# A change to a kernel

A Trainium2 kernel in raw Bass. Each change is traced through the code before it is run; then its result is given, and at the end why.

## The inputs

From the reference program:

~~~python
D_MODEL = 1024
BATCH = 1
SEQ = 512
DEPTH = 1
MIX_WIDTH = D_MODEL
GMLP_WIDTH = MIX_WIDTH // 2
RWKV_WIDTH = MIX_WIDTH - GMLP_WIDTH
HEAD_DIM = 64
GMLP_HEADS = GMLP_WIDTH // HEAD_DIM
RWKV_HEADS = RWKV_WIDTH // HEAD_DIM
CHUNK = 128
DECAY_LORA = 32
ICLR_LORA = 32
GATE_LORA = 96
RWKV_PROJ = 3 * RWKV_WIDTH + DECAY_LORA + ICLR_LORA + GATE_LORA
IN_WIDTH = 2 * GMLP_WIDTH + RWKV_PROJ
N_GROUPS = 4
EXPERTS_PER_GROUP = 8
N_EXPERTS = N_GROUPS * EXPERTS_PER_GROUP
TOP_K = 2
EXPERT_HIDDEN = 512
MOE_BLOCK = 128
RMS_EPS = 1e-6
LN_EPS = 1e-5
GN_EPS = 64e-5
DEPTH_2 = 2
PLE_DIM = 256
N_EVEN = (DEPTH_2 + 1) // 2
N_ODD = DEPTH_2 // 2
SSD_HEADS = 16
SSD_HEAD_DIM = 64
SSD_INNER = SSD_HEADS * SSD_HEAD_DIM
SSD_GROUPS = 2
SSD_HPG = SSD_HEADS // SSD_GROUPS
SSD_STATE = 128
SSD_CONV = 4
SSD_CHUNK = 128
SSD_XBC = SSD_INNER + 2 * SSD_GROUPS * SSD_STATE
SC_DIM = 1024
SC_CONV = 3
MIX_IN = SSD_INNER + SSD_XBC + SSD_HEADS + 3 * SC_DIM
MIX_OUT = SSD_INNER + SC_DIM
def setup_inputs(seed=0):
    out = dict(first_inputs(seed))
    for name, value in second_inputs(seed + 1).items():
        if name != "x":
            out[name + "_2"] = value
    return out
def setup_inputs(seed=0):
    import zlib
    import numpy as np
    out = dict(_drawn_inputs(seed))
    spreads = {}
    factors = {'ada_b': 4.974,
     'norm1_g': 3.462,
     'gmlp_ln_w': 7.621,
     'gmlp_ln_b': 29.05,
     'gmlp_bs': 3.46,
     'rwkv_w2': 6.962,
     'rwkv_a0': 2.727,
     'rwkv_k_k': 26.138,
     'rwkv_k_a': 5.449,
     'rwkv_gn_w': 27.071,
     'rwkv_gn_b': 46.335,
     'norm2_g': 3.524,
     'router_group_b': 8.0,
     'router_expert_b': 22.628,
     'ssd_conv_b_2': 8.0,
     'ssd_d_2': 4.399,
     'ssd_norm_w_2': 29.595,
     'b_qkv_2': 8.0,
     'attn_sinks_2': 8.0,
     'b_o_2': 5.052,
     'b_ple_gate_2': 8.0}
    for name, (base, spread) in spreads.items():
        noise = np.random.default_rng([zlib.crc32(name.encode()), seed]).standard_normal(out[name].shape)
        drawn = base * np.exp(spread * noise) if base else spread * noise
        out[name] = jnp.asarray(drawn.astype(out[name].dtype))
    for name, factor in factors.items():
        out[name] = (out[name] * factor).astype(out[name].dtype)
    return out
~~~

## The kernel

This version passes the check below. Parts that the changes do not touch are left out, as marked.

~~~python
from contextlib import ExitStack
import numpy as np
import concourse.bass as bass
from concourse import mybir
ALU = mybir.AluOpType
ACT = mybir.ActivationFunctionType
AX = mybir.AxisListType
F32 = mybir.dt.float32
I32 = mybir.dt.int32
F32R = mybir.dt.float32r
P = 128
SEQ = 512
# ... lines 13 to 15 left out
HD = 64
# ... lines 17 to 19 left out
UNIT = 2048
N_EXP = 32
# ... lines 22 to 24 left out
PAIRS = N_EXP // 2
LOW_ROWS = 64
# ... lines 27 to 30 left out
MAX_OVER = 2 * SEQ // (LOW_ROWS + 1)
OVER_STEPS = -(-(SEQ - LOW_ROWS) // P)
SBUF_AT = 16512
# ... lines 34 to 41 left out
QUARTER = UNIT // 4
PLAIN_GU = 2
S_AT = 2 * UNIT
FAST_AT = 3 * UNIT
A_AT = ((4 * UNIT, 8 * UNIT - 6 * QUARTER), (FAST_AT, 8 * UNIT - 6 * QUARTER))
# ... lines 47 to 49 left out
Q_CHANNELS = np.array([h * HD + d for h in Q_HEADS for d in range(HD)])
def chan(v):
    v = np.asarray(v).reshape(-1)
    n = -(-v.size // P)
    out = np.zeros((n * P,), v.dtype)
    out[: v.size] = v
    return out.reshape(n, P).T
def every(v):
    v = np.asarray(v).reshape(-1)
    return np.broadcast_to(v, (P, v.size))
def rows(w, k0, nk, cols):
    w = np.asarray(w)[k0 * P:(k0 + nk) * P][:, cols]
    return w.reshape(nk, P, -1).transpose(1, 0, 2)
def quarters(first, second, columns):
    return np.stack([rows(w, k0, 4, columns) for w, k0 in ((second, 0), (second, 4), (first, 0), (first, 4))], 1)
# ... lines 65 to 74 left out
] + [
    ("conv_w", 48, lambda a: np.concatenate([chan(a["ssd_conv_w_2"][0][t]) for t in range(4)], 1)),
    ("conv_b", 12, lambda a: chan(a["ssd_conv_b_2"][0])),
    ("sc_w", 24, lambda a: np.concatenate([chan(a["sc_conv_w_2"][0][t]) for t in range(3)], 1)),
    ("d_skip", 8, lambda a: chan(np.repeat(np.asarray(a["ssd_d_2"][0]), HD))),
# ... lines 80 to 83 left out
    ("b_q", 8, lambda a: chan(np.asarray(a["b_qkv_2"][0])[Q_CHANNELS])),
    ("b_k", 2, lambda a: chan(a["b_qkv_2"][0][1024:1280])),
    ("b_o", 8, lambda a: chan(a["b_o_2"][0])), ("b_ple", 16, lambda a: chan(a["b_ple_gate_2"])),
    ("router_w", 288, lambda a: np.concatenate(
        [rows(a["router_group_w"][0], 0, 8, slice(None)), rows(a["router_expert_w"][0], 0, 8, slice(None))], 2)),
    ("router_b", 36, lambda a: every(np.concatenate([a["router_group_b"][0], a["router_expert_b"][0]]))),
    ("b_v", 256, lambda a: every(a["b_qkv_2"][0][1280:1536])),
    ("sinks", 16, lambda a: every(np.asarray(a["attn_sinks_2"][0])[Q_HEADS])),
# ... lines 92 to 99 left out
def gm1(a):
    ws = np.asarray(a["gmlp_ws"][0]).transpose(2, 0, 1).reshape(P, 1024)
    return np.concatenate([ws, every(a["gmlp_ln_w"][0]), every(a["gmlp_ln_b"][0])], 1)
def gm2(a):
    out = np.zeros((P, 4, 512), np.float32)
    bs = np.asarray(a["gmlp_bs"][0])
# ... lines 106 to 108 left out
    out[0:32, 1] = np.asarray(a["rwkv_w2"][0])
    out[32:64, 1] = np.asarray(a["rwkv_a2"][0])
    out[:, 2] = every(a["rwkv_gn_w"][0])
    out[0:96, 3] = np.asarray(a["rwkv_g2"][0])
    return out.reshape(P, UNIT)
def moe_units(a):
# ... lines 115 to 122 stand in the diff
        plan.append((group, nk, nc, fill))
    def mat(group, key, layer, columns, k0=0, nk=KT):
        n = len(range(*columns.indices(1 << 20))) if isinstance(columns, slice) else len(columns)
        unit(group, nk, n, lambda a: rows(a[key][layer], k0, nk, columns))
# ... lines 127 to 144 left out
    for j in range(8):
        mat(("sc_ch", j), "w_in_mix_2", 0,
            np.r_[3600 + P * j:3728 + P * j, 4624 + P * j:4752 + P * j])
# ... lines 148 to 156 left out
    def ffn(layer):
        for half in range(2):
            for j in GATE_TILES[half]:
                if j < PLAIN_GU:
                    unit(("gu", layer, j), KT, 256, lambda a, j=j: np.concatenate(
                        [rows(a["w_ffn_gate_2"][layer], 0, 8, cols(P * j, P * j + P)),
                         rows(a["w_ffn_up_2"][layer], 0, 8, cols(P * j, P * j + P))], 2))
                else:
                    unit(("gu", layer, j), KT, 256, lambda a, j=j: quarters(
                        a["w_ffn_gate_2"][layer], a["w_ffn_up_2"][layer], cols(P * j, P * j + P)))
            for j in range(4):
                for k0, nk in HALF_UNITS[half]:
                    mat(("down", layer, half, j), "w_ffn_down_2", layer, cols(256 * j, 256 * j + 256), k0, nk)
# ... lines 170 to 177 left out
    for j in range(4):
        unit(("wo", j), KT, 256, lambda a, j=j: rows(
            np.asarray(a["w_o_2"][0])[Q_CHANNELS], 0, 8, cols(256 * j, 256 * j + 256)))
    ffn(1)
    return plan, n_first
PLAN, N_FIRST = dense_plan()
SPLIT_UNITS = [i for i, p in enumerate(PLAN) if p[0][0] not in ("ada",)]
SPLIT_NO = {i: n for n, i in enumerate(SPLIT_UNITS)}
UNITS_OF = {}
# ... lines 187 to 189 left out
FAST_NO = {u: i for i, u in enumerate(FAST)}
# ... lines 191 to 194 left out
def raw_plan():
    slot, use, before = ([None] * len(PLAN) for _ in range(3))
    last, uses = [None] * RAW, [0] * RAW
    for i, u in enumerate(LOAD_ORDER):
# ... lines 199 to 201 left out
        else:
            first_down = g[0] == "down" and g[2:] == (1, 0)
            ways = 2 if g[0] == "gu" or (g[0] == "down" and g[2] == 0) or first_down else\
                3 if g[0] in ("down", "ple_w") else 4
# ... lines 206 to 225 left out
LAST = PAIRS - 1
# ... lines 227 to 268 left out
        for which in ("mix", "ffn"):
# ... lines 270 to 302 left out
def build(nc, x_t, params, w_dense, p_t, w_moe, out_t, stop=None):
    ctx = ExitStack()
    with ctx:
        at_byte = [SBUF_AT]
# ... lines 307 to 319 left out
        gain = sb("gain", 64)
# ... lines 321 to 325 left out
        ident, ones, blk = (masks[:, P * i:P * i + P] for i in range(3))
# ... lines 327 to 333 left out
        def flat(lo, n):
            return arena[:, lo:lo + n]
        def area(lo, tiles):
            return arena[:, lo:lo + tiles * SEQ].rearrange("p (k t) -> p k t", k=tiles)
        X, H, SQA, YC = area(0, 8), area(4096, 8), area(8192, 8), area(22528, 8)
# ... lines 339 to 355 left out
        small = flat(sp + 4864, 512)
# ... lines 357 to 380 left out
        def parts_of(u, nk, nco):
            if u in FAST_NO:
                return fast_parts(A_AT[PLAN[u][0][1]][SPLIT_NO[u] % 2], 3 * QUARTER)
            if PLAN[u][0][0] == "down":
                return [v[:, 0:nk * nco].rearrange("p (k n) -> p k n", k=nk)
                        for v in fast_parts(A_AT[PLAN[u][0][1]][SPLIT_NO[u] % 2], 3 * QUARTER)]
            lo = 2 * (SPLIT_NO[u] % 2) * UNIT
            return [ring_r[:, lo + UNIT * i:lo + UNIT * i + nk * nco].rearrange("p (k n) -> p k n", k=nk)
                    for i in range(2)]
        def area_r(lo, tiles):
            if (lo, tiles) not in rounded:
                rounded[lo, tiles] = nc.alloc_sbuf_tensor_at(f"rounded{lo}_{tiles}", [P, tiles * SEQ], F32R,
                                                             offset=arena_at + 4 * lo)
# ... lines 394 to 396 left out
        class Ahead:
            def __init__(self, cut):
                self.cut, self.n, self.limit = cut, 0, N_FIRST - 1
# ... lines 400 to 407 left out
        def part_ready(eng, name, k):
            eng.wait_ge(sem("x_lo"), PART_NO[(name, k)] + 1)
        def part_hi_ready(eng, name, k):
            eng.wait_ge(sem("x_hi"), PART_NO[(name, k)] + 1)
        g1_at, g2_at = ((RAW + 2 * (SPLIT_NO[last_unit(g)] % 2)) * UNIT for g in (("zu", 1), ("zu", 0)))
        G1, G2 = ring[:, g1_at:g1_at + UNIT], ring[:, g2_at:g2_at + UNIT].rearrange("p (k n) -> p k n", k=4)
        LORAS = [(("lora_wa",), 64, 0), (("lora_g",), 96, 2)]
        VTMP = flat(sp, 2048)
        DECAY = -float(np.exp(-0.5))
# ... lines 417 to 421 left out
        MROW0, MROW = flat(sp, 2048), small
        H_P = parts(o + 3 * 2048, o + 5 * 2048, 8)
        CONV_P, GN_P = parts(14336, 4096, 4), parts(6144, 24576, 4)
        XI = flat(24576, 1024)
        XTS = [ring[:, g1_at + UNIT:g1_at + UNIT + 1024], flat(25600, 1024)]
        ABS = [t.rearrange("p (h t) -> p h t", h=8)
               for t in (ring[:, g1_at + UNIT + 1024:g1_at + 2 * UNIT], flat(18432, 1024))]
        AKS = [t.rearrange("p (h a t) -> p h a t", h=8, a=2)
               for t in (ring[:, g2_at + UNIT:g2_at + 2 * UNIT], flat(20480, 2048))]
# ... lines 431 to 453 left out
        FILLED_XT = [(0, 32, 32, 64), (64, 96, 96, P), (0, 64, 64, P)]
        SIDE, OVER = PAIRS, PAIRS + SIDE_SLOTS
        BLOCKS = OVER + MAX_OVER
# ... lines 457 to 463 stand in the diff
        side_i = ints[:, 88:88 + SIDE_SLOTS]
        side_in = ints[:, 92:92 + SIDE_SLOTS]
        order_i = ints[:, 96:96 + PAIRS]
# ... lines 467 to 489 left out
        ROW, BLK, EO = take_small(8), take_small(8), take_small(MAX_OVER + 1)
        DESC = take_small(8)
        EID, PAIR = take_small(32), take_small(8)
# ... lines 493 to 504 left out
        NONE = float(4 * SEQ)
# ... lines 506 to 511 left out
        OVER_LE = msmall[:, over_at:over_at + 32 * MAX_OVER].rearrange("p (b e) -> p b e", e=32)
        XG = [flat(MB + 6656 + 1024 * i, 1024) for i in range(2)]
        HB = [flat(21504 + 512 * i, 512) for i in range(2)]
        YS = [flat(12800, 1024), flat(13824, 512)]
# ... lines 516 to 520 left out
        def block_tile(b):
            n = BUFFER_OF[b]
            r = RING_BUFFER[n] if n < 4 else n
            t = ring[:, 2 * UNIT * r:2 * UNIT * (r + 1)] if n < 4 else flat((24576, 28672, 4096, 8192)[n - 4], 2 * UNIT)
            return t.rearrange("p (e n) -> p e n", e=2)
        def block_in(b):
            return sem(f"m_in{BUFFER_OF[b]}")
        def comb_bank(n):
            return bank(("comb", n)) if n < 4 else psD[:, (n - 4) // 2, (n - 4) % 2, :]
        def comb_at(k, m):
            return comb_bank(2 * m + k // 4)[:, P * (k % 4):P * (k % 4) + P]
        YG = [flat(4096 + 1024 * i, 1024) for i in range(4)] + [flat(28672 + 1024 * i, 1024) for i in range(4)]
        ZERO = YL = flat(17920, 1024)
        TOKEN = LAST_W = flat(20736, SEQ)
        DIAG = [flat(23296 + SEQ * c, SEQ) for c in range(2)]
        LAST_V = flat(33224, 2)
        w_rows = [psA[:, 1 + 2 * c, :] for c in range(2)]
        SQ3 = area(MB + 15360, 8)
        gate_bank, up_bank, y_banks = psD[:, 0, 0, :], psD[:, 0, 1, :], psD[:, 1, :, :]
        x_banks, h_bank = psA[:, 0:2, :], psA[:, 2, :]
        side_bank, y_side = psA[:, 2, :], psA[:, 3, :]
        XO, SG, HO = flat(16896, 1024), HB[0], flat(22528, 512)
        FILL_BANK = {"x": psD[:, 1, :, :], "xs": psA[:, 3, :], "h": psA[:, 0, :], "hs": psA[:, 1, :]}
# ... lines 544 to 564 left out
        def fill_target(name):
            what, p = name
            if what[0] == "x":
                return x_tiles(p % 2, what == "xs")
# ... lines 569 to 576 stand in the diff
            for n in range(4):
# ... lines 578 to 584 stand in the diff
                if l == 6:
                    token_rows_on_chip(sp_)
                if l == 7:
                    sp_.wait_ge(sem("rows_out"), 16 * 4)
                    filled_in(sp_, ("x", 0))
                if p > 0 and p not in pair_at:
                    sp_.wait_ge(sem("moe_consts"), 2)
# ... lines 592 to 600 stand in the diff
            n_over = sp_.value_load(over_i[0:1, MAX_OVER:MAX_OVER + 1], min_val=0, max_val=MAX_OVER)
# ... lines 602 to 612 stand in the diff
            sp_.wait_ge(sem("y_stored1"), 16 * SIDE_SLOTS)
            for m in range(4):
                for c in range(2):
                    sp_.dma_start(YG[4 * c + m], pair_rows[P * (4 * c + m):P * (4 * c + m + 1), :])\
                       .then_inc(sem(f"y_in{m}"), 16)
            load_dense(N_FIRST + 1)
            block_done(sp_, ("d", 1, LAST))
        def gather(pool, e, buf):
            return pool.indirect_dma_start(buf, None, token_rows,
                                           bass.IndirectOffsetOnAxis(ap=idx[:, e:e + 1], axis=0),
                                           bounds_check=SEQ - 1, oob_is_err=False)
        def gather_side(pool, p):
            return pool.indirect_dma_start(XG[1][0:64], None, token_rows,
                                           bass.IndirectOffsetOnAxis(ap=side_in[0:64, p:p + 1], axis=0),
                                           bounds_check=SEQ - 1, oob_is_err=False)
        side_rows = pair_rows.rearrange("r (h n) -> (r h) n", h=2)
        def scatter_side(pool, p):
            return pool.indirect_dma_start(side_rows, bass.IndirectOffsetOnAxis(ap=side_i[:, p:p + 1], axis=0),
                                           YS[1], None, bounds_check=4 * SEQ - 1, oob_is_err=False)
        def scatter(pool, e, buf):
            return pool.indirect_dma_start(pair_rows, bass.IndirectOffsetOnAxis(ap=pair_i[:, e:e + 1], axis=0),
# ... lines 634 to 642 left out
        def moe_pool(pool, step):
# ... lines 644 to 646 left out
            step(pool.iota(EID, [[1, 32]], base=0, channel_multiplier=0, allow_small_or_imprecise_dtypes=True))
            step(pool.iota(KEY0, [[-1, PAIRS]], base=PAIRS - 1, channel_multiplier=0,
                           allow_small_or_imprecise_dtypes=True))
            step(pool.memset(KEY0[:, 0:1], -float(4 * SEQ * PAIRS)))
            step(pool.memset(SLOT0, float(SIDE_AT[0])))
# ... lines 652 to 660 left out
            step(pool.tensor_tensor(PAIR_P, bc(SLOT, [P, PAIRS, PAIRS], 1), bc(EID[:, 0:PAIRS], [P, PAIRS, PAIRS], 2),
                                    ALU.subtract))
            step(pool.tensor_scalar(PAIR_P, PAIR_P, 0.0, None, ALU.is_equal))
            step(pool.tensor_tensor(PAIR_P, PAIR_P, bc(EID[:, 0:PAIRS], [P, PAIRS, PAIRS], 1), ALU.mult))
            half = PAIRS // 2
            while half:
                step(pool.tensor_tensor(PAIR_P[:, :, 0:half], PAIR_P[:, :, 0:half], PAIR_P[:, :, half:2 * half], ALU.add))
                half //= 2
# ... lines 669 to 706 left out
            n_over = pool.value_load(over_i[0:1, MAX_OVER:MAX_OVER + 1], min_val=0, max_val=MAX_OVER)
            with pool.If(n_over > 0):
                for b in range(MAX_OVER):
# ... lines 710 to 713 left out
        def moe_act(act, step, root, ahead, x_hi):
            for k in range(KT):
                act.wait_ge(sem("x_mixed"), k + 1)
                act.activation(SQA[:, k, :], X[:, k, :], ACT.Square).then_inc(sem("sq2"), 1)
            root(stat)
# ... lines 719 to 743 left out
            def y_copy(p):
# ... lines 745 to 749 left out
                dst = YL if p == LAST else YS[0]
                act.activation(dst.rearrange("p (h n) -> p h n", h=2), y_banks, ACT.Copy).then_inc(sem("y_copied"), 1)
            take_rows(("x", 0))
            for p in range(PAIRS):
# ... lines 754 to 759 left out
                if p > 0:
                    take_rows(("h", p - 1))
                    y_copy(p - 1)
# ... lines 763 to 769 stand in the diff
                with act.Fori(0, MAX_OVER) as b:
                    act.wait_ge(sem("o_pe"), b * 4 + 1)
                    act.activation(XO, x_banks, ACT.Copy).then_inc(sem("o_xe"), 1)
                    act.wait_ge(sem("o_pe"), b * 4 + 2)
# ... lines 774 to 782 left out
            ahead(N_FIRST)
            for m in range(1, 4):
                scale_rows(m)
            for m in range(4):
                for k in range(KT):
# ... lines 788 to 803 stand in the diff
            ready(dve, ("ss", 2))
            by_token(("ss", 2), PRE2)
            step(dve.tensor_scalar(stat, stat, 1.0 / D, 1e-6, ALU.mult, ALU.add))
            inv_sqrt(dve.nop(), stat)
# ... lines 808 to 810 left out
            for k in range(KT):
                dve.scalar_tensor_tensor(H[:, k, :], X[:, k, :], gain[:, k:k + 1], bank(sb2),
# ... lines 813 to 818 left out
            take(lgb, dve.tensor_copy(LGT[0:36], bank(lgb)[0:36]))
# ... lines 820 to 822 left out
            take(lgb, dve.tensor_tensor(LG, bank(lgb)[:, 0:144].rearrange("p (m e) -> p m e", m=4),
                                        bc(pc("router_b"), [P, 4, 36], 1), ALU.add))
            def top(values, top_v, diff, weight, onehot, n):
                step(dve.tensor_reduce(top_v, values, AX.X, ALU.max))
# ... lines 827 to 829 left out
                step(dve.tensor_reduce(T4, weight, AX.X, ALU.max))
# ... lines 831 to 835 left out
            step(dve.tensor_reduce(SEL, TMP, AX.X, ALU.add))
# ... lines 837 to 852 left out
            take(rk, dve.tensor_tensor(RK, BASE, inside, ALU.add))
            two = CNT.rearrange("p (q o) -> p q o", o=2)
            step(dve.tensor_tensor(KEY, two[:, :, 0], two[:, :, 1], ALU.max))
            step(dve.scalar_tensor_tensor(KEY, KEY, float(PAIRS), KEY0, ALU.mult, ALU.add))
            step(dve.tensor_tensor(PAIR_2, bc(KEY, [P, PAIRS, PAIRS], 1), bc(KEY, [P, PAIRS, PAIRS], 2), ALU.is_gt))
            step(dve.tensor_reduce(RANK, PAIR_2, AX.X, ALU.add))
            step(dve.tensor_scalar(SLOT, RANK, float(PAIRS - SIDE_AT[0]), -float(PAIRS - 1), ALU.is_ge, ALU.mult))
# ... lines 860 to 863 left out
            def places(column, row):
                for value, chosen in ((column, BLK), (row, ROW)):
                    step(dve.tensor_tensor(TB, OHAB, bc(value.rearrange("p m e -> p (m e)"), [P, 2, P], 1), ALU.mult))
                    step(dve.tensor_reduce(chosen, TB.rearrange("p c (m e) -> p (c m) e", m=4), AX.X, ALU.add))
# ... lines 868 to 874 left out
            step(dve.tensor_scalar(HIGH, RK, float(LOW_ROWS), float(LOW_ROWS), ALU.is_ge, ALU.mult))
# ... lines 876 to 878 left out
            step(dve.tensor_scalar(IN_FIRST, BLK, 0.0, float(P), ALU.is_gt, ALU.mult))
# ... lines 880 to 888 left out
            take(ix, dve.tensor_scalar(idv, bank(ix)[:, 0:PAIRS], NONE, None, ALU.add))
            step(dve.tensor_scalar(idt, idv, float(SEQ), -float(SEQ), ALU.is_ge, ALU.mult))
            dve.tensor_tensor(idx[:, 0:PAIRS], idt, idv, ALU.add).then_inc(sem("routed"), 1)
            dve.tensor_copy(pair_i[:, 0:PAIRS], idv)
            for c in range(2):
                dve.tensor_scalar(LAST_V[:, c:c + 1], idv[:, LAST:LAST + 1], -float(SEQ * c), None, ALU.add)
            step(dve.tensor_copy(RANK_E.rearrange("p (q o) -> p q o", o=2), bc(RANK, [P, PAIRS, 2], 2)))
            step(dve.tensor_scalar(MORE, RANK_E, float(SIDE_SLOTS), float(SIDE_ROWS), ALU.is_lt, ALU.mult))
            step(dve.scalar_tensor_tensor(LEFT, CNT, -float(LOW_ROWS), MORE, ALU.add, ALU.subtract))
            step(dve.tensor_scalar(OVB, LEFT, 0.0, None, ALU.is_gt))
            for n in range(1, OVER_STEPS):
                step(dve.scalar_tensor_tensor(OVB, LEFT, float(n * P), OVB, ALU.is_gt, ALU.add))
# ... lines 901 to 903 left out
            step(dve.tensor_scalar(BAS, BAS, float(OVER - 1 - SIDE), None, ALU.add))
            step(dve.tensor_scalar(HIGH, RK, float(LOW_ROWS), None, ALU.is_ge))
            step(dve.scalar_tensor_tensor(BASE, HIGH, -float(LOW_ROWS), bc(ROW0, [P, 4, 32], 1), ALU.mult, ALU.add))
            step(dve.tensor_scalar(MORE, MORE, float(LOW_ROWS), None, ALU.add))
            step(dve.tensor_tensor(OHS, RK, bc(MORE, [P, 4, 32], 1), ALU.subtract))
            step(dve.tensor_scalar(QQ, OHS, 0.0, None, ALU.is_ge))
            for n in range(1, OVER_STEPS):
                step(dve.scalar_tensor_tensor(QQ, OHS, float(n * P), QQ, ALU.is_ge, ALU.add))
            step(dve.tensor_tensor(TA, QQ, bc(BAS, [P, 4, 32], 1), ALU.add))
            step(dve.scalar_tensor_tensor(TA, QQ, 0.0, TA, ALU.is_gt, ALU.mult))
            step(dve.tensor_scalar(RANK_E, RANK_E, float(SIDE), None, ALU.add))
# ... lines 915 to 918 left out
            step(dve.scalar_tensor_tensor(OHS, QQ, -float(P), OHS, ALU.mult, ALU.add))
            step(dve.tensor_scalar(OHS, OHS, float(P), None, ALU.add))
# ... lines 921 to 925 left out
            step(dve.tensor_reduce(GS, GE, AX.X, ALU.add))
# ... lines 927 to 931 left out
            def late_places():
                dve.wait_ge(sem("late_idx"), 1)
                step(dve.tensor_scalar(LATE_V, side_bank[:, 0:LATE], NONE, None, ALU.add))
                step(dve.tensor_scalar(LATE_T, LATE_V, float(SEQ), -float(SEQ), ALU.is_ge, ALU.mult))
# ... lines 936 to 939 left out
                for q in range(4):
                    at_q = slice(32 * (q - q % 2), 32 * (q - q % 2) + 32)
                    step(dve.tensor_scalar(SIDE_V[32 * q:32 * q + 32], LATE_V[at_q, 0:SIDE_SLOTS], 2.0, float(q % 2),
                                           ALU.mult, ALU.add))
                dve.tensor_copy(side_i, SIDE_V).then_inc(sem("routed"), 1)
            def overflow_blocks():
                step(dve.tensor_tensor(OVER_LE, bc(INC, [P, MAX_OVER, 32], 1), bc(EID[:, 0:MAX_OVER], [P, MAX_OVER, 32], 2),
# ... lines 947 to 952 stand in the diff
                if p in SIDE_AT:
                    dve.wait_ge(sem("gu_done"), side_count(p))
                else:
# ... lines 956 to 973 left out
            def last_weights():
                dve.wait_ge(sem("moe_consts"), 3)
                dve.wait_ge(sem("last_w"), 3)
                for c in range(2):
                    step(dve.scalar_tensor_tensor(DIAG[c], TOKEN, LAST_V[:, c:c + 1], w_rows[c],
# ... lines 979 to 998 left out
            n_over = dve.value_load(over_i[0:1, MAX_OVER:MAX_OVER + 1], min_val=0, max_val=MAX_OVER)
            with dve.If(n_over > 0):
                with dve.Fori(0, MAX_OVER) as b:
                    dve.wait_ge(sem("o_sg"), b + 1)
                    dve.tensor_tensor(HB[1], SG, up_bank, ALU.mult).then_inc(sem("o_h"), 1)
# ... lines 1004 to 1014 stand in the diff
                   .then_inc(sem("y_summed"), 1)
            sum_rows(0)
            ahead(N_FIRST)
            sum_rows(1)
            for m in range(4):
                if m in (1, 2):
                    sum_rows(m + 1)
                for k in range(KT):
                    dve.wait_ge(sem("combined"), 2 * m + k // 4 + 1)
# ... lines 1024 to 1033 stand in the diff
                if k < KT:
                    dve.scalar_tensor_tensor(X[:, k, :], X[:, k, :], pc("final_g", k), small[:, :],
                                             ALU.mult, ALU.mult).then_inc(sem("x_final"), 1)
                if k >= 1:
                    x_lo("x0", k - 1, X0_P, X[:, k - 1, :])
            ahead(N_FIRST + 1)
# ... lines 1040 to 1042 left out
        def moe_tensor(pe, aux, filled, dense, colsum, product, keep_clock, spread):
            out = aux(("ss", 2))
            for k, src in enumerate([PRE2, SQA[:, 6, :], SQA[:, 7, :]]):
                pe.wait_ge(sem("presum" if k == 0 else "sq2"), 1 if k == 0 else 6 + k)
                mm = pe.matmul(out, ones, src, start=(k == 0), stop=(k == 2))
# ... lines 1048 to 1071 left out
            filled(pe.matmul(out[:, P:2 * P], ones, sums, start=True, stop=True))
# ... lines 1073 to 1088 left out
            def down(tiles):
# ... lines 1090 to 1104 left out
            def fill(name):
                what, p = name
                if what[0] == "x":
                    pe.wait_ge(sem(f"xg_in{int(what == 'xs')}"), 16 * (p if what == "x" else sides_before(p) + 1))
                    src = XG[what == "xs"]
# ... lines 1110 to 1113 left out
                else:
                    pe.wait_ge(sem("h_done"), main_count(p) if what == "h" else side_count(p))
                    src = HB[what == "hs"]
# ... lines 1117 to 1119 left out
                for k in range(KT if what[0] == "x" else 4):
                    rows_ = src[0:P if what in ("x", "h") else 64, P * k:P * k + P]
# ... lines 1122 to 1132 left out
            def gate_up_block(j, p):
                b = ("gu", j, p)
                pe.wait_ge(block_in(b), 16 * BUFFER_USE[b])
# ... lines 1136 to 1164 left out
            def down_block(i, p):
                b = ("d", i, p)
                pe.wait_ge(block_in(b), 16 * BUFFER_USE[b])
# ... lines 1168 to 1234 left out
            with pe.If(n_over > 0):
                pe.wait_ge(sem("y_copied"), PAIRS)
                pe.wait_ge(sem("y_side_copied"), SIDE_SLOTS)
                with pe.Fori(0, MAX_OVER) as b:
# ... lines 1239 to 1242 left out
                    gate_up([over_tile(j) for j in range(4)]).then_inc(sem("o_pe"), 1)
# ... lines 1244 to 1253 left out
            def square_sum(m):
                blk_ = slice(P * m, P * m + P)
# ... lines 1256 to 1421 left out
        def second_act(act, step, root, ahead, x_hi):
# ... lines 1423 to 1435 left out
            act.activation(gain[0:16, 56:57], pc("a_log")[0:16], ACT.Exp).then_inc(sem("dt_exp"), 1)
# ... lines 1437 to 1443 left out
            for q in range(12):
# ... lines 1445 to 1448 left out
                dst = YS2[:, q, :] if q < 8 else BC[:, q - 8, :]
# ... lines 1450 to 1452 left out
                act.activation(dst, dst, ACT.Silu).then_inc(sem("xbc_done"), 1)
# ... lines 1454 to 1514 left out
            def layer_norm(n, root_done=lambda: None, part_done=lambda k: None):
                for k in range(KT):
                    act.wait_ge(sem("ln_c"), KT * n + k + 1)
                    act.activation(SQ2K[:, k, :], X[:, k, :], ACT.Square).then_inc(sem("ln_sq"), 1)
# ... lines 1519 to 1522 left out
                def add_bias(k):
                    part_ready(act, (("gu", "ple")[n % 2], layer), k)
                    act.activation(X[:, k, :], X[:, k, :], ACT.Identity, bias=bias[k]).then_inc(sem("ln_x"), 1)
# ... lines 1526 to 1686 left out
        def second_vector(dve, step, take, inv_sqrt, ahead, x_lo, by_token):
# ... lines 1688 to 1760 left out
            for q in range(12):
                g, b = ("xbc", q // 2), q % 2
                dst = YS2[:, q, :] if q < 8 else BC[:, q - 8, :]
# ... lines 1764 to 1837 left out
            def ys_lo(j):
                part_hi_ready(dve, "ys", j)
                dve.tensor_tensor(YS_LO[:, j, :], YS2[:, j, :], YS_HI[j], ALU.subtract)\
                   .then_inc(sem("x_lo"), 1)
# ... lines 1842 to 1865 left out
            def layer_norm(n):
# ... lines 1867 to 1881 left out
                for k in range(KT + 1):
# ... lines 1883 to 1885 left out
                    if k >= 1:
                        part_hi_ready(dve, (("gu", "ple")[n % 2], layer), k - 1)
                        dve.scalar_tensor_tensor(X_P[1][:, k - 1, :], X[:, k - 1, :],
                                                 pc(f"ln_{which}_b", 8 * layer + k - 1), X_P[0][:, k - 1, :],
                                                 ALU.add, ALU.subtract).then_inc(sem("x_lo"), 1)
# ... lines 1891 to 1912 left out
            for layer in range(2):
# ... lines 1914 to 1921 left out
                def input_sums():
# ... lines 1923 to 1931 left out
                    for i in range(4):
# ... lines 1933 to 1937 left out
                        dve.tensor_tensor(SUM_P[1][:, cs], SUMS[i], SUM_P[0][:, cs], ALU.subtract)\
                           .then_inc(sem("x_lo"), 1)
# ... lines 1940 to 1968 left out
                def hidden_lo(s):
# ... lines 1970 to 1972 left out
                    dve.tensor_tensor(lo_, CB[s % 2][:, 0:2, :], hi, ALU.subtract).then_inc(sem("x_lo"), 1)
# ... lines 1974 to 1980 left out
                def plain_lo(j):
                    part_hi_ready(dve, ("hid", layer), j)
                    dve.tensor_tensor(HID_P[1][:, j, :], TH[j], HID_P[0][:, j, :], ALU.subtract)\
                       .then_inc(sem("x_lo"), 1)
# ... lines 1985 to 2096 left out
        def second_tensor(pe, aux, filled, dense, colsum, weights, product, tile_of, spread_stat, keep_clock):
# ... lines 2098 to 2150 left out
            for j in range(8):
# ... lines 2152 to 2159 left out
                for o_ in range(2):
                    h = 2 * j + o_
                    for c in range(4):
                        cs = slice(P * c, P * c + P)
                        dst = out[HD * o_:HD * o_ + HD, cs]
# ... lines 2165 to 2366 left out
        def _(sp_):
            sp_.dma_start(XF, x_t).then_inc(sem("x_in"), 16)
            sp_.dma_start(par[:, :], params).then_inc(sem("par_in"), 16)
            def load(i):
                _, nk, nco, _ = PLAN[i]
                slot, before = RAW_SLOT[i], RAW_BEFORE[i]
                if before is not None:
# ... lines 2374 to 2382 left out
                    if slot == 3 and done:
                        sp_.wait_ge(sem("units_done"), last_unit(("down", layer_of(done[-1]), 1, 3)) + 1)
# ... lines 2385 to 2387 left out
            for i in LOAD_ORDER[:N_FIRST]:
# ... lines 2389 to 2394 left out
                if i == last_unit(("zu", 1)) + RAW:
                    for n, h in ((1, 0), (0, 1)):
                        at = g1_at if n == 0 else g2_at
                        sp_.wait_ge(sem("units_done"), last_unit(("zu", h)) + 1)
                        sp_.dma_start(ring[:, at:at + UNIT], w_dense[len(PLAN) + n]).then_inc(sem(f"gm{n + 1}_in"), 16)
# ... lines 2400 to 2410 left out
            step = Steps(pool, sem("pool_step"))
# ... lines 2412 to 2479 left out
        def _(act):
            step = Steps(act, sem("act_step"))
            roots = [0]
            def root(ap):
                roots[0] += 1
                act.wait_ge(sem("root_in"), roots[0])
                act.activation(ap, ap, ACT.Sqrt).then_inc(sem("root_out"), 1)
            def cut(n):
# ... lines 2488 to 2492 left out
                src = raw_quarters(FAST_NO[u], 1, 3) if u in FAST_NO else ring_of(u, nk, nco)
                act.activation(parts_of(u, nk, nco)[0], src, ACT.Copy).then_inc(sem("w_hi"), 1)
            ahead = Ahead(cut)
            ahead.limit = last_unit(("zu", 1))
            def x_hi(dst, src, **kw):
                act.activation(dst, src, ACT.Identity if kw else ACT.Copy, **kw).then_inc(sem("x_hi"), 1)
            act.wait_ge(sem("x_in"), 16)
            act.activation(SQAF[:, 0:2048], XF[:, 0:2048], ACT.Square).then_inc(sem("sq1"), 1)
            act.wait_ge(sem("pool_step"), 1)
# ... lines 2502 to 2519 left out
            def halves(name, h, buf, first):
                ahead.enter((name, h))
                group_ready(act, (name, h))
                for b in range(2):
                    n = first + 2 * h + b
                    act.activation(buf[:, 2 * h + b, :], dbank((name, h))[:, b, :], ACT.Identity,
                                   scale=gain[:, 8 + n:9 + n]).then_inc(sem("shift_a"), 1)
                if (name, h) != ("r", 0):
                    ahead.leave((name, h))
            def lora(g, w, i, n):
                ahead.enter(g)
                group_ready(act, g)
                act.activation(LO[0:w, i, :], dbank(g)[0:w, 0, :], ACT.Identity,
                               scale=gain[0:w, 8 + n:9 + n]).then_inc(sem("shift_a"), 1)
# ... lines 2534 to 2557 left out
            act.activation(gain[:, 32:48], gain[:, 48:64], ACT.Exp, scale=DECAY).then_inc(sem("chunk_gain"), 1)
# ... lines 2559 to 2597 left out
            def chain_copy(name, c, dst, src):
                chain_ready(act, name, c)
                act.activation(dst, src, ACT.Copy).then_inc(sem("chain_free"), 1)
# ... lines 2601 to 2655 left out
        def _(dve):
            step = Steps(dve, sem("dve_step"))
            asked = [0]
            def inv_sqrt(ins, ap):
                asked[0] += 1
                ins.then_inc(sem("root_in"), 1)
                dve.wait_ge(sem("root_out"), asked[0])
                step(dve.reciprocal(ap, ap))
            def ask_root():
                asked[0] += 1
                dve.nop().then_inc(sem("root_in"), 1)
                return asked[0]
            def inverse(count, ap):
                dve.wait_ge(sem("root_out"), count)
                step(dve.reciprocal(ap, ap))
            def take(name, ins):
                ins.then_inc(freed(name), 1)
                dve.wait_ge(freed(name), AUX_NO[name] // 4 + 1)
            def by_token(name, scratch):
# ... lines 2675 to 2678 left out
            def cut(n):
# ... lines 2680 to 2683 left out
                src = raw_quarters(FAST_NO[u], 1, 3) if u in FAST_NO else ring_of(u, nk, nco)
                dve.tensor_tensor(lo_, src, hi, ALU.subtract).then_inc(sem("w_lo"), 1)
            ahead = Ahead(cut)
            ahead.limit = last_unit(("zu", 1))
            def x_lo(name, k, both, src):
                part_hi_ready(dve, name, k)
                dve.tensor_tensor(both[1][:, k, :], src, both[0][:, k, :], ALU.subtract).then_inc(sem("x_lo"), 1)
# ... lines 2691 to 2703 left out
            def normed(tiles):
                for k in tiles:
                    ins = dve.tensor_tensor(H[:, k, :], X[:, k, :], small[:, :], ALU.mult)
# ... lines 2707 to 2773 left out
            half = small[:, 64:80]
# ... lines 2775 to 2890 left out
            def both(m):
# ... lines 2892 to 2912 left out
            def level_5(d):
                for q in range(2):
# ... lines 2915 to 2923 left out
                    take(n_, dve.tensor_tensor(XTS[d % 2][:, qs], XTS[d % 2][:, qs], bank(n_), ALU.add))
            def level_6(d):
                for q in range(2):
# ... lines 2927 to 2929 left out
                    take(n_, dve.tensor_tensor(XTS[d % 2][:, qs], XTS[d % 2][:, qs], bank(n_), ALU.add))
                    dve.nop().then_inc(sem("x_new"), 1)
            def new_state(c):
                chain_ready(dve, "st", c)
                fac = gain[:, 32:48].rearrange("p (j c) -> p j c", c=4)[:, :, c:c + 1].to_broadcast([P, 4, P])
# ... lines 2935 to 2944 left out
            def centred(c):
                n_ = ("gnm", c)
                ready(dve, n_)
                take(n_, dve.scalar_tensor_tensor(chunk(V, c), bank(n_).rearrange("p (j t) -> p j t", j=4), -1.0 / HD,
                                                  chunk(V, c), ALU.mult, ALU.add))
                dve.nop().then_inc(sem("gn_c"), 1)
            def variance(c):
# ... lines 2952 to 2954 left out
                take(n_, dve.tensor_scalar(chunk_norm(c), bank(n_)[rows_, 0:P], 1.0 / HD, 64e-5, ALU.mult, ALU.add))
                return ask_root()
            def scales(c, asked_at):
                inverse(asked_at, chunk_norm(c))
                dve.nop().then_inc(sem("norm"), 1)
            def normed(c):
# ... lines 2961 to 2963 left out
                take(n_, dve.tensor_tensor(v, v, bank(n_).rearrange("p (j t) -> p j t", j=4), ALU.mult))
# ... lines 2965 to 2968 left out
                take(g_, dve.tensor_tensor(v, v, bank(g_).rearrange("p (j t) -> p j t", j=4), ALU.mult))
                if c >= 2:
                    dve.nop().then_inc(sem("y_halves"), 1)
            def yc_lo(k, dst, src, hi):
                part_hi_ready(dve, "yc", k)
                dve.tensor_tensor(dst, src, hi, ALU.subtract).then_inc(sem("x_lo"), 1)
# ... lines 2975 to 2994 left out
            ahead.limit = N_FIRST - 1
# ... lines 2996 to 3001 left out
            for h in range(4):
                ahead.enter(("w_out", h))
                group_ready(dve, ("w_out", h))
                for b in range(2):
                    j = 2 * h + b
                    dve.scalar_tensor_tensor(X[:, j, :], dbank(("w_out", h))[:, b, :], mod[:, 16 + j:17 + j],
                                             X[:, j, :], ALU.mult, ALU.add).then_inc(sem("x_mixed"), 1)
                dve.wait_ge(sem("x_mixed"), 2 * h + 2)
                dve.nop().then_inc(group_freed(("w_out", h)), 1)
# ... lines 3011 to 3017 stand in the diff
        @block.tensor
        def _(pe):
            done_aux = [0]
# ... lines 3021 to 3037 left out
            def keep_clock(bank_, n):
                for _ in range(n):
                    pe.matmul(bank_, ones, masks[:, 0:SEQ], start=True, stop=True)
            def dense(group, rhs, widths=(P, P), at=None, order=lambda k: k, part=None, half_done=None):
# ... lines 3042 to 3046 left out
                units = UNITS_OF[group]
                k0, total = 0, sum(nk for _, nk, _ in units)
                for i, (u, nk, nco) in enumerate(units):
# ... lines 3050 to 3071 left out
            def tile_of(both):
                return lambda k: (both[0][:, k, :], both[1][:, k, :])
            def colsum(name, src, tiles, m=ones, ready_at=None):
                out = aux(name)
                for k in range(tiles):
                    if ready_at is not None:
                        pe.wait_ge(sem(ready_at[0]), ready_at[1](k))
                    mm = pe.matmul(out, m, src(k), start=(k == 0), stop=(k == tiles - 1))
# ... lines 3080 to 3087 left out
            def modulation(c, j, unit):
                out = aux(("mr", c, j))
                u, nk, nco = UNITS_OF[("ada", unit)][0]
# ... lines 3091 to 3104 left out
            pe.wait_ge(sem("pool_step"), 1)
# ... lines 3106 to 3280 left out
            def half(lv, d):
# ... lines 3282 to 3344 left out
            def w_out(h, k0, k1):
# ... lines 3346 to 3351 left out
                for b in range(2):
                    for k in range(k0, k1):
                        both = CONV_P if k < 4 else GN_P
# ... lines 3355 to 3443 left out
~~~

## The check

Each version is built for the chip and then run in the instruction-level simulator with its race detector on. The run must end, and the outputs must be finite and agree with the reference within bounds. A version can fail by a data race, a semaphore race, a deadlock, NaN or inf, wrong values, a read of memory that it has not written, or a refusal by the build. The simulator fills memory that was never written with NaN and refuses most reads of bytes that still belong to an earlier tile.

## Change 1, to the kernel above

~~~diff
--- before.py
+++ after.py
@@ -115,8 +115,9 @@
     w = {key: np.asarray(a[f"moe_w_{key}"][0]) for key in ("gate", "up", "down")}
     both = np.concatenate([w[key].reshape(N_EXP, 4, 2, P, HID).transpose(0, 1, 3, 2, 4) for key in ("gate", "up")], 4)
     down = w["down"].reshape(N_EXP, 2, 2, P, D).transpose(0, 1, 3, 2, 4)
-    return np.ascontiguousarray(
-        np.concatenate([both.reshape(N_EXP, 4, P, UNIT), down.reshape(N_EXP, 2, P, UNIT)], 1).astype(np.float32))
+    units = np.concatenate([both.reshape(N_EXP, 4, P, UNIT), down.reshape(N_EXP, 2, P, UNIT)], 1)
+    by_pair = units.reshape(PAIRS, 2, 6, P, UNIT).transpose(0, 2, 3, 1, 4)
+    return np.ascontiguousarray(by_pair.astype(np.float32))
 def dense_plan():
     plan = []
     def unit(group, nk, nc, fill):
@@ -457,7 +458,8 @@
         X0_P = parts(14336, 27648, 8)
         token_rows = nc.dram_tensor("token_rows", (SEQ, D), F32, kind="Internal").ap()
         pair_rows = nc.dram_tensor("pair_rows", (2 * SEQ, D), F32, kind="Internal").ap()
-        ints = nc.alloc_sbuf_tensor_at("ints", [P, 112], I32, offset=at_byte[0])
+        ints = nc.alloc_sbuf_tensor_at("ints", [P, 144], I32, offset=at_byte[0])
+        over_pair, over_half = (ints[:, 112 + 16 * i:112 + 16 * i + MAX_OVER] for i in range(2))
         idx = ints[:, 0:BLOCKS]
         over_i = ints[:, 36:37 + MAX_OVER]
         pair_i = ints[:, 52:52 + BLOCKS]
@@ -569,8 +571,8 @@
             return h_tiles(what == "hs")
         def bc(ap, shape, axis):
             return ap.unsqueeze(axis).to_broadcast(shape)
-        def expert_unit(e, j, tile):
-            return tile, w_moe[e, j].rearrange("e p n -> p (e n)")
+        def expert_unit(q, e, j, tile):
+            return tile, w_moe[q, j, :, e].rearrange("q p e n -> p (q e n)")
         def over_tile(j):
             return flat(24576 + UNIT * (j % 4), UNIT)
         def token_rows_on_chip(eng):
@@ -578,7 +580,6 @@
                 eng.wait_ge(sem(f"aux_free{n}"), (AUX_NO[("ht", 3, 1)] - n) // 4 + 1)
         def moe_sync(sp_, load_dense):
             sp_.wait_ge(sem("units_done"), N_FIRST)
-            pair_weights = w_moe.rearrange("(q e) u p n -> q e u p n", e=2)
             pair_at = {}
             for l, b in enumerate(LOADS):
                 kind, j, p = b
@@ -592,9 +593,10 @@
                     pair_at[p] = sp_.value_load(order_i[0:1, p:p + 1], min_val=0, max_val=PAIRS - 1)
                 if l >= BLOCK_SLOTS:
                     block_done(sp_, BLOCK_ORDER[l - BLOCK_SLOTS])
-                unit = pair_weights[0:1, :, j + 4 * (kind == "d")] if p == 0 else\
-                    pair_weights[bass.ds(pair_at[p], 1), :, j + 4 * (kind == "d")]
-                sp_.dma_start(block_tile(b), unit.rearrange("q e p n -> p (q e) n")).then_inc(block_in(b), 16)
+                unit = w_moe[0:1, j + 4 * (kind == "d")] if p == 0 else\
+                    w_moe[bass.ds(pair_at[p], 1), j + 4 * (kind == "d")]
+                sp_.dma_start(block_tile(b).rearrange("p e n -> p (e n)"), unit.rearrange("q p e n -> p (q e n)"))\
+                   .then_inc(block_in(b), 16)
             block_done(sp_, ("gu", 2, LAST))
             load_dense(N_FIRST)
             sp_.wait_ge(sem("over_ready"), 1)
@@ -602,11 +604,12 @@
             with sp_.If(n_over > 0):
                 sp_.wait_ge(sem("m_used"), len(BLOCK_ORDER))
                 for b in range(MAX_OVER):
-                    ex = sp_.value_load(over_i[0:1, b:b + 1], min_val=0, max_val=N_EXP - 1)
+                    pair_ = sp_.value_load(over_pair[0:1, b:b + 1], min_val=0, max_val=PAIRS - 1)
+                    half = sp_.value_load(over_half[0:1, b:b + 1], min_val=0, max_val=1)
                     for j in range(6):
                         if j == 4:
                             sp_.wait_ge(sem("o_pe"), b * 4 + 2)
-                        dst, src = expert_unit(bass.ds(ex, 1), j, over_tile(j))
+                        dst, src = expert_unit(bass.ds(pair_, 1), bass.ds(half, 1), j, over_tile(j))
                         sp_.dma_start(dst, src).then_inc(sem("o_weights"), 16)
                     sp_.wait_ge(sem("o_stored"), (b + 1) * 16)
             sp_.wait_ge(sem("y_stored0"), 16 * PAIRS)
@@ -763,7 +766,6 @@
                     silu(p)
             take_rows(("h", PAIRS - 1))
             ahead.limit = len(PLAN)
-            act.activation(gain[:, 31:32], ones[:, 0:1], ACT.Sqrt)
             n_over = act.value_load(over_i[0:1, MAX_OVER:MAX_OVER + 1], min_val=0, max_val=MAX_OVER)
             y_copy(LAST)
             with act.If(n_over > 0):
@@ -788,16 +790,15 @@
                     act.wait_ge(sem("x_moe"), KT * m + k + 1)
                     act.activation(SQ3[:, k, P * m:P * m + P], X[:, k, P * m:P * m + P], ACT.Square)\
                        .then_inc(sem("sq3"), 1)
-                if m > 1:
-                    root(small[:, P * (m - 2):P * (m - 1)])
-                if m == 2:
-                    ahead(N_FIRST + 1)
-            for m in (2, 3):
-                root(small[:, P * m:P * m + P])
+                if m > 0:
+                    root(small[:, P * (m - 1):P * m])
+            root(small[:, 3 * P:4 * P])
             for k in range(KT):
                 act.wait_ge(sem("x_final"), k + 1)
                 x_hi(X0_P[0][:, k, :], X[:, k, :])
-        def moe_vector(dve, step, take, inv_sqrt, ahead, x_lo, by_token):
+                if k == 3:
+                    ahead(N_FIRST + 1)
+        def moe_vector(dve, step, take, inv_sqrt, ask_root, inverse, ahead, x_lo, by_token):
             dve.nop().then_inc(sem("moe_start"), 1)
             step(dve.memset(HB[1], 0.0))
             step(dve.scalar_tensor_tensor(gain[:, 0:8], mod[:, 32:40], 1.0, pc("norm2_g"), ALU.add, ALU.mult))
@@ -947,6 +948,13 @@
                                        ALU.is_le))
                 step(dve.tensor_reduce(EO[:, 0:MAX_OVER], OVER_LE, AX.X, ALU.add))
                 step(dve.tensor_scalar(EO[:, 0:MAX_OVER], EO[:, 0:MAX_OVER], float(N_EXP - 1), None, ALU.min))
+                step(dve.tensor_reduce(EID[:, 0:MAX_OVER], OVER_LE.rearrange("p b (q o) -> p b q o", o=2)[:, :, :, 1],
+                                       AX.X, ALU.add))
+                step(dve.tensor_scalar(EID[:, 0:MAX_OVER], EID[:, 0:MAX_OVER], float(PAIRS - 1), None, ALU.min))
+                step(dve.tensor_copy(over_pair, EID[:, 0:MAX_OVER]))
+                step(dve.scalar_tensor_tensor(EO[:, 0:MAX_OVER], EID[:, 0:MAX_OVER], -2.0, EO[:, 0:MAX_OVER],
+                                              ALU.mult, ALU.add))
+                step(dve.tensor_copy(over_half, EO[:, 0:MAX_OVER]))
                 step(dve.tensor_copy(EO[:, MAX_OVER:MAX_OVER + 1], INC[:, 31:32]))
                 dve.tensor_copy(over_i[:, 0:MAX_OVER + 1], EO[:, 0:MAX_OVER + 1]).then_inc(sem("over_ready"), 1)
             def hidden_rows(p):
@@ -1004,11 +1012,11 @@
                     dve.wait_ge(sem("o_pe"), b * 4 + 3)
                     dve.tensor_copy(HO, h_bank).then_inc(sem("o_hte"), 1)
                     dve.wait_ge(sem("o_stored"), (b + 1) * 16)
-            def mean_root(m):
+            def mean(m):
                 blk_ = slice(P * m, P * m + P)
                 dve.wait_ge(sem("ss3"), m + 1)
                 step(dve.tensor_scalar(small[:, blk_], comb_bank(m)[:, 0:P], 1.0 / D, 1e-6, ALU.mult, ALU.add))
-                inv_sqrt(dve.nop(), small[:, blk_])
+                return ask_root()
             def sum_rows(m):
                 dve.wait_ge(sem("y_scaled"), m + 1)
                 dve.scalar_tensor_tensor(YG[m], YG[4 + m], W2[:, m, :], YG[m], ALU.mult, ALU.add)\
@@ -1024,10 +1032,13 @@
                     dve.scalar_tensor_tensor(X[:, k, P * m:P * m + P], comb_at(k, m),
                                              mod[:, 40 + k:41 + k], X[:, k, P * m:P * m + P],
                                              ALU.mult, ALU.add).then_inc(sem("x_moe"), 1)
-                if m > 1:
-                    mean_root(m - 2)
-            mean_root(2)
-            mean_root(3)
+                if m in (1, 2):
+                    asked_ = mean(m - 1)
+            inverse(asked_, small[:, 0:2 * P])
+            asked_ = mean(2)
+            mean(3)
+            inverse(asked_, small[:, 2 * P:3 * P])
+            inverse(asked_ + 1, small[:, 3 * P:4 * P])
             for k in range(4):
                 dve.nop().then_inc(freed(("comb", k)), 1)
             for k in range(KT + 1):
@@ -3011,7 +3022,7 @@
             if stop == 1:
                 dve.nop().then_inc(sem("result"), 1)
                 return
-            moe_vector(dve, step, take, inv_sqrt, ahead, x_lo, by_token)
+            moe_vector(dve, step, take, inv_sqrt, ask_root, inverse, ahead, x_lo, by_token)
             if stop == 2:
                 return
             second_vector(dve, step, take, inv_sqrt, ahead, x_lo, by_token)
~~~

### Trace

1. The hunks in order.
- `moe_units`: the host array becomes [16 pairs, 6 units, 128, 2 experts, 2048].
- `ints`: 112 to 144 words. `over_pair` is words 112 to 126 and `over_half` is 128 to 142.
- `expert_unit` indexes `w_moe[q, j, :, e]`.
- `moe_sync`: `pair_weights` is removed, both sides of each pair load become flat rows, and the overflow loop loads two values per block.
- `moe_act`: the dummy Sqrt into `gain[:, 31:32]` goes, the roots move one m earlier, and `ahead(N_FIRST + 1)` moves into the `x_hi` loop.
- `overflow_blocks`: five new DVE steps on `EID`, `EO`, `over_pair` and `over_half`.
- `mean_root` becomes `mean` with a later `inverse`, touching `small`, `root_in` and `root_out`. The last hunk passes the two helpers.

2. Host layout. `units` is [32, 6, 128, 2048]. The reshape gives [q, e, u, p, n], and transpose (0,2,3,1,4) gives [q, u, p, e, n]. Expert 2q+e, unit u therefore sits at `[q, u, :, e]`. The old pair load delivered element (p, e, n) of unit u. The new `w_moe[q:q+1, u]`, rearranged to "p (q e n)", delivers e·2048+n. The destination `block_tile(b).rearrange("p e n -> p (e n)")` undoes the split that `block_tile` made over 4096 contiguous words. Both sides are [128, 4096], and the down units (j + 4) follow the same rule.

3. Can "(q e n)" be formed when the q stride is not twice the e stride? Here q has count 1. The old `expert_unit` merged "e p n -> p (e n)" with e of count 1 and a large stride, in code that built, so a size-one dimension merges. The new expression has q and e both of count 1, and yields [1, 128, 1, 2048] to [128, 2048], which matches `over_tile(j)`.

4. DMA legality. Rows of 16 KiB have 128 partitions outermost, far below 65,535 descriptors per engine. Each still adds 16 to `block_in(b)`, matching `16 * BUFFER_USE[b]`. Overflow weights still number six transfers per block on `o_weights`, so no PE threshold shifts.

5. Overflow arithmetic. `OVER_LE[b, e]` is INC[e] <= b. INC is read as a running count, since its last entry becomes the block total. The row is then ones followed by zeros, and its sum s is the expert. The new reduce takes o = 1, so it counts odd indices 2q+1 < s, which is floor(s/2). For s = 0 this gives pair 0, half 0. For s = 7 it gives pair 3, half 1. For s = 32 EO is clamped to 31 and EID from 16 to 15, giving half 31-30 = 1. Both stay inside the `value_load` bounds.

6. Who writes `over_pair` and `over_half` before SP reads them? Both copies are `step` operations on DVE, and they precede the `over_i` copy that increments `over_ready`. SP waits `sem("over_ready"), 1` before the loads. The reduce input is [P, 15, 16] with inner step 2 and output [P, 15], all fp32 in SBUF, which is legal on VectorE. The final copies convert whole small numbers to int32.

7. Is `EID` still needed as an iota afterwards? The Pool's printed use is in the PAIR_P steps, at routing time. The first overflow step reads `EID[:, 0:15]` itself and is stepped before the overwrite. Calls after it, and lines 669 to 706 of the Pool, are left out, so a later reader cannot be settled. `over_i[0:15]` now holds halves. The printed readers of `over_i` take only column MAX_OVER, on every engine.

8. Space and registers. `ints` grows 128 bytes, and its neighbours are not printed. SP now makes 30 overflow loads instead of 15. The Trainium skill does not say how many such values fit, and no refusal follows from the lines shown.

9. Roots by hand. Let r be the counts asked before this part. DVE at m=0 updates X only. At m=1 it runs `sum_rows(2)`, eight X updates and `mean(0)`, so root_in is r+1. At m=2 it runs `sum_rows(3)`, X updates and `mean(1)`, giving r+2. At m=3 it updates X, then `inverse` waits root_out r+2. ACT at m=1 squares block 1 and roots block 0, at m=2 it roots block 1, and at m=3 it squares block 3 before waiting for r+3. DVE's m=3 updates do not wait on that root. Next `mean(2)` gives r+3, `mean(3)` gives r+4, and ACT roots blocks 2 and 3. `inverse(asked_)` waits r+3 and `inverse(asked_ + 1)` waits r+4. The order matches and no cycle appears between these two.

10. Does PE close a cycle? `mean(0)` now waits ss3 >= 1 before `sum_rows(3)`, where formerly it came after. If PE issued `square_sum(0)` only behind the products of block 3, a cycle would exist. Its calls are in left-out lines. An order with `square_sum(0)` behind the block 2 products works, because `sum_rows(2)` precedes `mean(0)`. `square_sum(1)` behind block 3 works too, since `sum_rows(3)` precedes `mean(1)`. No failure is shown.

11. PSUM banks. `mean(m)` reads comb bank m after ss3. Block 0 products occupy comb banks 0 and 1, and block 1 products occupy 2 and 3. The sq3 squares of a block follow its `x_moe`. Comb bank 1 held block 0 only, which was consumed at m=0, so an earlier `mean(1)` meets no product of blocks 2 or 3, which are in comb banks 4 to 7.

12. Are early writes of `small` safe? `mean(0)` writes columns 0 to 127 while `sum_rows(3)` has yet to read W2. W2's placement is not printed, and nothing printed puts it in `small`. Each block is written by a stepped DVE op before the `root_in` nop. ACT roots it in place, and the reciprocal waits for `root_out`. The joint reciprocal of columns 0 to 255 waits for the second root, and ACT's single in-order stream makes the first complete as well.

13. Moved `ahead`. ACT does `x_hi` 0 to 3, the cut of N_FIRST+1, then 4 to 7. DVE `x_lo` 4 waits for that `x_hi`, so the cut must not depend on DVE's own later `ahead`. The cut needs the raw load, which SP issues after the `y_in` loads. It writes the same destination later than before. The SP queue needs nothing from this DVE loop in the printed lines. The removed Sqrt had no reader or semaphore: the build places table loads itself.

14. Weighing. The layout, index arithmetic and root counts close. The riskiest new access is SP's read of `over_pair` and `over_half`, closed by `sp_.wait_ge(sem("over_ready"), 1)`. What remains are the unseen PE order of `square_sum(0)`, a possible later use of `EID` and SP register demand. The forecast is a pass.

Verdict before the run: it passes the check (chance of passing: 77 in 100).

### Result

The version failed with a data race.

~~~text
RaceCondition: Single-core race (core 0)
WRITE(arena_57) without proper synchronization with prior op READ(arena_57) which is Pool instruction #77, but this WRITE is only synchronized with Pool instructions through #74.
Prior Instruction I-2193 :  PL TensorTensor wait:S[pool_step]>=68 out=[dt.float32@arena_57_set+21248:[[33600, 128], [1, 256]]] in=[dt.float32@arena_57_set+21248:[[33600, 128], [1, 256]], dt.float32@arena_57_set+14204:[[33600, 128], [0, 16], [1, 16]]] op=AluOpType.mult  update:S[pool_step]++1
Current Instruction I-6396 : DVE TensorReduce wait:S[dve_step]>=301 out=[dt.float32@arena_57_set+14204:[[33600, 128], [1, 15]]] in=[dt.float32@arena_57_set+13109:[[33600, 128], [32, 15], [2, 16]]] op=AluOpType.add axis=AxisListType.X  update:S[dve_step]++1
~~~

## Trying a fix

The message sets DVE's `tensor_reduce`, writing 15 words at 14204, against Pool instruction #77, the `ALU.mult` into `PAIR_P` that reads 16 words at 14204 through `bc(EID[:, 0:PAIRS], ...)`. DVE is synchronized with Pool only through #74. Change 1's reduce into `EID[:, 0:MAX_OVER]` set it off. `step` orders DVE against its own earlier reads, not against Pool's. Step 7 left `EID` open for later readers; the fault is already in the printed one. The second write, the `PAIRS - 1` clamp, has the same slip. A repair must order those writes behind every Pool read or leave the iota alone. A wait would rest on Pool lines left out. Counting in `EO` and `OVER_LE`, scratch of these steps already, removes both writes and needs no new space.

~~~diff
--- before.py
+++ after.py
@@ -947,12 +947,10 @@
                 step(dve.tensor_tensor(OVER_LE, bc(INC, [P, MAX_OVER, 32], 1), bc(EID[:, 0:MAX_OVER], [P, MAX_OVER, 32], 2),
                                        ALU.is_le))
-                step(dve.tensor_reduce(EO[:, 0:MAX_OVER], OVER_LE, AX.X, ALU.add))
-                step(dve.tensor_scalar(EO[:, 0:MAX_OVER], EO[:, 0:MAX_OVER], float(N_EXP - 1), None, ALU.min))
-                step(dve.tensor_reduce(EID[:, 0:MAX_OVER], OVER_LE.rearrange("p b (q o) -> p b q o", o=2)[:, :, :, 1],
-                                       AX.X, ALU.add))
-                step(dve.tensor_scalar(EID[:, 0:MAX_OVER], EID[:, 0:MAX_OVER], float(PAIRS - 1), None, ALU.min))
-                step(dve.tensor_copy(over_pair, EID[:, 0:MAX_OVER]))
-                step(dve.scalar_tensor_tensor(EO[:, 0:MAX_OVER], EID[:, 0:MAX_OVER], -2.0, EO[:, 0:MAX_OVER],
-                                              ALU.mult, ALU.add))
+                even, odd = (OVER_LE.rearrange("p b (q o) -> p b q o", o=2)[:, :, :, i] for i in range(2))
+                step(dve.tensor_reduce(EO[:, 0:MAX_OVER], odd[:, :, 0:PAIRS - 1], AX.X, ALU.add))
+                step(dve.tensor_copy(over_pair, EO[:, 0:MAX_OVER]))
+                step(dve.tensor_tensor(even[:, :, 0:PAIRS - 1], even[:, :, 0:PAIRS - 1], odd[:, :, 0:PAIRS - 1],
+                                       ALU.subtract))
+                step(dve.tensor_reduce(EO[:, 0:MAX_OVER], even, AX.X, ALU.add))
                 step(dve.tensor_copy(over_half, EO[:, 0:MAX_OVER]))
                 step(dve.tensor_copy(EO[:, MAX_OVER:MAX_OVER + 1], INC[:, 31:32]))
~~~

No DVE line printed for the overflow writes `EID` any more. For a row of s ones the first 15 odd entries sum to the pair, and the even sum less that is the half: s = 7 gives 3 and 1, s = 30 gives 15 and 0, s = 32 gives 15 and 1, so no clamp is needed. `OVER_LE` is spent afterwards. The left-out PE order of `square_sum` and the moved `ahead` could still hide a deadlock or race. Chance of passing: 84 in 100.

The patched version passed the check.

The run confirms that with no DVE write to `EID` in the overflow steps the race is gone and no second fault shows; the patched version was not run on a chip. It cures the fault with no added wait, and keeps the pair layout, the loads and the moved roots. It gives up only the expert number in `EO` and the two clamps, which the shorter ranges replace. No other printed place needs mending.

## Why change 1 failed

In the kernel before the change, `EID` was safe without any edge at this place: after `pool.iota` the printed lines of both engines only read it, and these reads of SBUF by Pool and DVE need no order between them. A write by one engine needs every earlier read on another engine to be finished, and `step` gives that only within DVE. The Trainium skill's architecture page supplies the rule: engines run in parallel and meet only through semaphores. The `subtract` that also reads `EID` stands two Pool instructions before the `ALU.mult`, so it is #75 and lies beyond #74 as well.

A chip is exposed too: if DVE came first, Pool would multiply by pair numbers in the first 15 words, where it needs 0 to 14. How often timing allows that is not run.

The trace in hindsight. Step 7 went wrong. It said "The Pool's printed use is in the PAIR_P steps, at routing time" and took that phrase as an order. It then looked for readers later in the code and treated the earlier Pool readers as finished. No wait was quoted that places them before the DVE reduce.

The printed code gave the warning: the printed body of `overflow_blocks` waits on nothing from Pool before its new write. A missing edge from an earlier read to a new write was the direct question.

Step 14 ranked the read of `over_pair` and `over_half` as the riskiest access, although those words are new and guarded by `over_ready`. The real risk was a shared buffer turned from read-only into scratch. It did list "a possible later use of `EID`", but that was the wrong direction. The layout and the root order of the change stand unaltered in the patched version, which passes. The trace named no second fault.

To carry over. When a change reuses a constant tile as scratch, list every reader on other engines and name the wait that puts each read before the new write; a reader that stands earlier in the source is not thereby finished.
